# A change to a kernel

A Trainium2 kernel in Tile. Each change is traced through the code before it is run; then its result is given, and at the end why.

## The inputs

From the reference program:

~~~python
D_MODEL = 1024
BATCH = 1
SEQ = 512
DEPTH = 2
EPS = 1e-6
ROPE_THETA = 10000.0
D_FF = 2816
CONV_K = 4
BLOCK = 128
D_MIX = 2 * D_MODEL
SSD_WIDTH = D_MIX // 2
SSD_HEAD_DIM = 64
SSD_HEADS = SSD_WIDTH // SSD_HEAD_DIM
SSD_GROUPS = 2
SSD_STATE = 128
SSD_CONV_DIM = SSD_WIDTH + 2 * SSD_GROUPS * SSD_STATE
SSD_CHUNK = 128
ML_WIDTH = D_MIX - SSD_WIDTH
ML_HEADS = 4
ML_V_DIM = ML_WIDTH // ML_HEADS
ML_QK_DIM = ML_V_DIM // 2
ML_CHUNK = 128
HY_SPLITS = (SSD_WIDTH, SSD_CONV_DIM, SSD_HEADS, ML_HEADS * ML_QK_DIM, ML_HEADS * ML_QK_DIM,
             ML_WIDTH, ML_WIDTH, ML_HEADS, ML_HEADS)
HY_IN = sum(HY_SPLITS)
ATT_HEAD_DIM = 64
ATT_HEADS = D_MODEL // ATT_HEAD_DIM
IDX_HEADS = ATT_HEADS // 2
IDX_DIM = ATT_HEAD_DIM
TOPK_MAX = 256
SA_SPLITS = (ATT_HEADS * ATT_HEAD_DIM, ATT_HEAD_DIM, ATT_HEAD_DIM, IDX_HEADS * IDX_DIM, IDX_DIM, IDX_HEADS)
SA_IN = sum(SA_SPLITS)
N_EVEN = (DEPTH + 1) // 2
N_ODD = DEPTH // 2
~~~

The reference program's inputs, by name, type and shape:

~~~text
x: float32 [1, 512, 1024]
positions: int32 [1, 512]
ffn_norm: float32 [2, 2, 1024]
ffn_w_gate: float32 [2, 2, 1024, 2816]
ffn_w_up: float32 [2, 2, 1024, 2816]
ffn_w_down: float32 [2, 2, 2816, 1024]
mix_norm: float32 [2, 1024]
hy_w_in: float32 [1, 1024, 5656]
hy_conv_w: float32 [1, 4, 1536]
hy_conv_b: float32 [1, 1536]
hy_dt_bias: float32 [1, 16]
hy_a_log: float32 [1, 16]
hy_d_skip: float32 [1, 16]
hy_ssd_norm: float32 [1, 1024]
hy_igate_bias: float32 [1, 4]
hy_fgate_bias: float32 [1, 4]
hy_mlstm_norm: float32 [1, 1024]
hy_w_out: float32 [1, 2048, 1024]
sa_w_in: float32 [1, 1024, 1736]
sa_q_norm: float32 [1, 64]
sa_k_norm: float32 [1, 64]
sa_w_out: float32 [1, 1024, 1024]
~~~

## The kernel

This version passes the check below. Parts that the changes do not touch are left out, as marked.

~~~python
import functools
import math
from contextlib import ExitStack
from itertools import chain
import concourse.bass as bass
import concourse.tile as tile
from concourse import mybir
from concourse.masks import make_identity
F32 = mybir.dt.float32
F32R = mybir.dt.float32r
AF = mybir.ActivationFunctionType
ALU = mybir.AluOpType
AX = mybir.AxisListType
P = 128
T = 512
NB = T // P
D = 1024
KC = D // P
# ... lines 19 to 24 left out
NOTCAUSAL, TAKEN = -3.0e38, -3.4e38
# ... lines 26 to 65 left out
        n, before = len(self.steps), set()
# ... lines 67 to 91 left out
        after = [[] for _ in range(n)]
# ... lines 93 to 167 left out
class Trunk:
# ... lines 169 to 181 left out
    def split(self, hi, lo, src, eng="act"):
        nc = self.nc
        if eng == "act":
            nc.scalar.activation(hi, src, AF.Copy)
        else:
            nc.vector.tensor_copy(hi, src)
        return nc.vector.tensor_tensor(lo, src, hi.bitcast(F32), op=ALU.subtract)
    def ring(self, which):
        r = self.rings[which]
        r[0] += 1
        i = (r[0] - 1) % len(r[1])
        return i, r[1][i]
    def raw(self, src, n, w):
        raw = self.ring("raw")[1][:, 0 : n * w].rearrange("p (n w) -> p n w", w=w)
        self.nc.sync.dma_start(raw, src)
        return raw
    def form(self, raw):
        nc = self.nc
        _, n, w = raw.shape
        f = self.ring("any")[1][:, :, 0 : n * w].rearrange("p i (n w) -> p i n w", w=w)
        if self.stage == "mix0" and self.summing:
            nc.scalar.activation(f[:, 1], raw, AF.Copy, scale=-1.0)
            nc.gpsimd.dma_start(f[:, 1], raw, accum_op=ALU.add)
            nc.scalar.activation(f[:, 0], raw, AF.Copy)
        else:
            self.split(f[:, 0], f[:, 1], raw)
        return f[:, 0], f[:, 1]
# ... lines 209 to 214 stand in the diff
        mm(out, l[0], r[0], start=start, stop=False)
        mm(out, l[0], r[1], start=False, stop=False)
        mm(out, l[1], r[0], start=False, stop=stop)
    def gemm_feat(self, ps, w, m):
        for k in range(KC):
            hi, lo = (x[:, k % 4, m * P : (m + 1) * P] for x in w[k // 4])
            self.mm3(ps, (hi, lo), (self.xg[0][k], self.xg[1][k]), k == 0, k == KC - 1)
    def setup(self):
        nc, a = self.nc, self.a
        consts = self.consts
        self.ident, self.ones, self.par, self.triu, self.last = (consts[:, i] for i in range(5))
        self.mhalf = consts[:, 7, 16 : 16 + NB]
        make_identity(nc, self.ident)
        nc.vector.memset(self.mhalf, -0.5)
        nc.vector.memset(self.ones, 1.0)
        self.ones1 = self.ones[:, 0:1]
        self.params(0, 48, ((0, 32, "ffn_norm", "l i (c p) -> (l i c) p"), (32, 48, "mix_norm", "l (c p) -> (l c) p")))
    def params(self, lo, hi, parts):
        nc = self.nc
        rows = self.tmp.tile([P, P], F32, name="prow", tag="t1")
        for r0, r1, name, form in parts:
            nc.scalar.dma_start(rows[r0 - lo : r1 - lo], self.a[name].rearrange(form, p=P))
        pt = self.aux("ptpar", (P,))
        nc.tensor.transpose(pt[:, 0 : hi - lo], rows[0 : hi - lo], self.ident[0 : hi - lo, 0 : hi - lo])
        nc.vector.tensor_copy(self.par[:, lo:hi], pt[:, 0 : hi - lo])
    def setup_hybrid(self):
# ... lines 241 to 245 left out
        nc.gpsimd.affine_select(
            out=self.triu, in_=self.ones, pattern=[[1, P]], base=0, channel_multiplier=-1, compare_op=ALU.is_ge, fill=0.0
        )
        nc.gpsimd.affine_select(
            out=self.last, in_=self.ones, pattern=[[0, P]], base=-(P - 1), channel_multiplier=1, compare_op=ALU.is_ge,
            fill=0.0,
# ... lines 252 to 256 left out
    def load_x(self, which, ahead):
# ... lines 258 to 267 left out
        part, (ms, rcol) = self.cols[:, 1], (self.cols[:, 0, i] for i in range(2))
# ... lines 269 to 275 left out
        self.vtt(4, lambda: ms, lambda: part[:, 0], lambda: part[:, 1], ALU.add, ["ms"], ["part"])
        self.v(4, lambda: nc.vector.tensor_scalar(ms, ms, 1.0 / D, EPS, op0=ALU.mult, op1=ALU.add), ["ms"], ["ms"])
        self.p(64, lambda: nc.gpsimd.tensor_tensor(rcol, ms, self.mhalf, op=ALU.pow), ["ms"], ["rcol"])
# ... lines 279 to 294 left out
    def split_gain(self, hi, lo, src, g):
        nc = self.nc
        nc.scalar.activation(hi, src, AF.Copy, scale=g)
        return nc.vector.scalar_tensor_tensor(lo, src, g, hi.bitcast(F32), op0=ALU.mult, op1=ALU.subtract)
# ... lines 299 to 324 left out
    def rms_col(self, ssq, n):
# ... lines 326 to 328 left out
        ms, rcol = (self.cols[:, self.turn, i] for i in range(2))
        self.turn = 1 - self.turn
        nc.vector.tensor_scalar(ms, ps[:, 0:NB], 1.0 / n, EPS, op0=ALU.mult, op1=ALU.add)
        nc.gpsimd.tensor_tensor(rcol, ms, self.mhalf, op=ALU.pow)
        return rcol
    def rows_of(self, cols, name="prow"):
        n = cols.shape[-1]
        pr = self.aux(name, (n, P))
        for b in range(n):
            self.nc.tensor.transpose(pr[:, b], cols[:, b : b + 1].to_broadcast([P, P]), self.ident)
        return pr
    ROOMS = dict(rows=(0, 512, 1024), ce=(1536, 2048, 2560), xd=(3072, 4096), st=(5120,), btok=(6144,), cbs=(6400,), v=(6656,),
                 mrows=(0, 512), qs=(1536, 2048), ktok=(3072, 3584), hst=(5120,), kept=(1024, 2560, 4096, 4608))
# ... lines 342 to 351 left out
    def spread(self, cols, n, name):
# ... lines 353 to 355 left out
        rows = self.gsm.tile([NB * n, P], F32, name="spread", tag=name)
        nc.vector.tensor_copy(rows, pt[0 : NB * n])
        out = self.dram.tile([NB, n, P], F32, name=name, tag=name)
        nc.sync.dma_start(out.rearrange("b n p -> (b n) p"), rows)
        return out
    def rows_from(self, src, kind):
        rows = self.room(kind, 4, P)
        self.nc.sync.dma_start(rows, src.rearrange("n p -> (n p)").partition_broadcast(P).rearrange("q (n p) -> q n p", p=P))
        return rows
    def settle(self):
        nc = self.nc
        if self.pending == 2:
            self.rcol = self.rms_col([x() for x, _ in self.ssqs], D)
        if self.pending == 1:
            nc.scalar.activation(self.rrow, self.rows_of(self.rcol).rearrange("p a b -> p (a b)"), AF.Copy)
        self.pending = max(self.pending - 1, 0)
    A11, A12, A22, S1, S2, S3, S4 = range(7)
# ... lines 373 to 383 left out
    def parts(self, n, hi, lo, src, hik, lok, srck):
        nc = self.nc
        self.s(n, lambda: nc.scalar.activation(hi(), src(), AF.Copy), srck, hik)
        self.v(
            n, lambda: nc.vector.tensor_tensor(lo(), src(), hi().bitcast(F32), op=ALU.subtract), srck + hik, lok
        )
    def block(self, src, par):
# ... lines 391 to 393 left out
        rows = src.rearrange("(q two p) n -> two p q n", two=2, p=P)[par]
        self.plan.add("sync", 1.7, lambda: self.nc.sync.dma_start(raw, rows), (), [("raw", i)], 3.2)
        return i, raw
    def made(self, block, summed=False):
        i, raw = block
        _, n, w = raw.shape
        j, f = self.ring("any")
        f = f[:, :, 0 : n * w].rearrange("p i (n w) -> p i n w", w=w)
        self.both(lambda: f, [("f", j, 0)], [("f", j, 1)], raw, [("raw", i)], summed)
        return j, f
    def both(self, f, hik, lok, raw, rawk, summed):
        nc = self.nc
        n = math.prod(raw.shape[1:])
        if summed:
            self.s(n, lambda: nc.scalar.activation(f()[:, 1], raw, AF.Copy, scale=-1.0), rawk, lok)
            self.plan.add("gpsimd", 0.85, lambda: nc.gpsimd.dma_start(f()[:, 1], raw, accum_op=ALU.add), rawk + lok, lok, 5.5)
            self.s(n, lambda: nc.scalar.activation(f()[:, 0], raw, AF.Copy), rawk, hik)
# ... lines 411 to 415 left out
    def forms(self, t, tk):
# ... lines 417 to 419 left out
        tt = lambda o, x, y, op: self.vtt(
            H, lambda: t()[:, o], lambda: t()[:, x], lambda: t()[:, y], op, [tk(o)], [tk(x), tk(y)]
        )
# ... lines 423 to 430 left out
        tt(5, 4, 0, ALU.subtract)
        split(3, 5, slice(4, 6))
        tt(6, 0, 1, ALU.subtract)
        tt(7, 2, 5, ALU.subtract)
# ... lines 435 to 440 left out
    def xforms(self, q0, tiles):
# ... lines 442 to 458 left out
        tt = lambda o, x, y, op: self.vtt(T, block[o], block[x], block[y], op, bk[o], bk[x] + bk[y])
        split(self.A11, 0)
        tt(4, 1, 3, ALU.add)
        split(self.S1, 4)
        tt(5, 4, 0, ALU.subtract)
        split(self.S2, 5)
        split(self.A12, 2)
        tt(6, 0, 1, ALU.subtract)
        split(self.S3, 6)
        tt(7, 2, 5, ALU.subtract)
        split(self.S4, 7)
        split(self.A22, 3)
# ... lines 471 to 481 left out
    def seven(self, raws, xf, late, kept, evac):
        nc = self.nc
        b11, b21, b12, b22 = raws
# ... lines 485 to 488 left out
        def mul(ps, block, form, start, summed=False, f=None, ss=(0, 1)):
            j, f = made = f or self.made(block, summed)
            ps, psk = ps
            for s in ss:
                col = slice(s * P, (s + 1) * P)
                for q in range(nq):
                    self.times(
                        ps, psk, s, (j, lambda q=q, col=col: (f[:, 0, q, col], f[:, 1, q, col])),
                        lambda q=q: xf[q][0](form), xf[q][1](form), start and q == 0, q == nq - 1, not start, H, 0.355,
                    )
            return made
        def keep(to, ps):
            (to, tok), (ps, psk) = to, ps
            self.s(T, lambda: nc.scalar.activation(to(), ps()[:, :, 0:H], AF.Copy), [(*psk, 0), (*psk, 1)], tok)
        def less(o, x, y):
            n = nq * 256
            self.vtt(n, lambda: o[1], lambda: x[1], lambda: y[1], ALU.subtract, [("raw", o[0])],
                     [("raw", x[0]), ("raw", y[0])])
            return o
        A, D = self.pair("pA", "pA"), self.pair("pD", "pB")
        mul(A, b11, self.A11, True)
        keep(kept[0], A)
        if late:
            B = self.pair("pB", "pB")
            mul(B, b21, self.A12, True, True)
            c11(B, kept[0])
            mul(D, less(b11, b12, b11), self.S1, True)
            keep(kept[2], D)
            mul(A, less(t2, b22, b11), self.S2, False)
            keep(kept[1], A)
            f22 = mul(D, b22, self.S4, False, True, ss=(0,))
            mul(A, less(b12, b22, b12), self.S3, False)
            c22(A, kept[2])
            mul(D, b22, self.S4, False, f=f22, ss=(1,))
            c12(D, kept[1])
        else:
            mul(D, less(b11, b12, b11), self.S1, True)
            keep(kept[2], D)
            mul(A, less(t2, b22, b11), self.S2, False)
            keep(kept[1], A)
            B = self.pair("pB", "pB")
            mul(B, b21, self.A12, True, True)
            c11(B, kept[0])
            mul(A, less(b12, b22, b12), self.S3, False)
            c22(A, kept[2])
            mul(D, b22, self.S4, False, True)
            c12(D, kept[1])
        mul(A, less(t2, b21, t2), self.A22, False)
        c21(A, None)
# ... lines 538 to 559 left out
    def unit(self, raws, stream, late, summed):
# ... lines 561 to 563 left out
        for qs in ((0, 1), (2, 3)):
            for i in range(4):
# ... lines 566 to 568 left out
                if len(f) < 4:
                    f.append(self.made(raws[i], i >= summed))
                j, b = f[i]
                for s in range(2):
                    col = slice(s * P, (s + 1) * P)
                    for q in qs:
# ... lines 575 to 580 left out
                if 2 * qs[0] + i in ((2, 4) if late else (1, 3)):
# ... lines 582 to 586 left out
        r = lambda: rrow.unsqueeze(1).to_broadcast([P, 2, T])
# ... lines 588 to 594 left out
    def settle_later(self):
        nc = self.nc
        if self.pending == 2:
            ps = Lazy(lambda: self.aux("pssq", (T,)))
            ms, rcol = (self.cols[:, self.turn, i] for i in range(2))
# ... lines 600 to 602 left out
            self.v(4, lambda: nc.vector.tensor_scalar(ms, ps()[:, 0:NB], 1.0 / D, EPS, op0=ALU.mult, op1=ALU.add),
                   ["pssq"], ["ms"])
            self.p(64, lambda: nc.gpsimd.tensor_tensor(rcol, ms, self.mhalf, op=ALU.pow), ["ms"], ["rcol"])
        if self.pending == 1:
            rcol, rows = self.rcol, []
            self.t(0.4, lambda: rows.append(self.rows_of(rcol)), ["rcol"], ["prow"])
            self.s(T, lambda: nc.scalar.activation(self.rrow, rows[0].rearrange("p a b -> p (a b)"), AF.Copy),
                   ["prow"], ["rrow"])
        self.pending = max(self.pending - 1, 0)
    def prep_later(self, which, k, last, squares=True, half=None):
# ... lines 613 to 629 left out
        for j in (k, k + 1):
# ... lines 631 to 633 left out
            self.s(n, lambda hi=hi, x=x, g=g: nc.scalar.activation(hi(), x, AF.Copy, scale=g), self.xk(j, halves), hik)
            def low(hi=hi, lo=lo, x=x, g=g, j=j):
                ins = nc.vector.scalar_tensor_tensor(lo(), x, g, hi().bitcast(F32), op0=ALU.mult, op1=ALU.subtract)
# ... lines 637 to 653 left out
    def ffn(self, l, i, nxt, first=(), stream=iter(())):
# ... lines 655 to 658 left out
        for u0, u1 in GROUPS:
            hid = []
            for u in range(u0, u1):
                col = slice(u * 256, u * 256 + 256)
                raws = first if first and not u else [self.block(w[:, col], par) for w in (wg, wu) for par in range(2)]
                if u < EIGHT:
                    made = self.unit(raws, stream, bool(first) and not u, 3 * (1 - u) if first else 4)
                    next(made)
                    xf += self.xforms(2 * u, tiles)
                    t, tk = next(made)
# ... lines 669 to 703 left out
    def store_later(self, dp):
        nc = self.nc
        for b in range(0, NB, 2):
# ... lines 707 to 716 left out
            rows = self.out[0, b * P : (b + 2) * P, dp * 256 : (dp + 1) * 256].rearrange("(b p) n -> p b n", p=P)
            pk, ok = [("pot", dp, b)], [("sq", b // 2)]
            self.t(0.5, turn, self.xk(2 * dp, (b // 2,)) + self.xk(2 * dp + 1, (b // 2,)), pk)
            self.s(T, lambda ot=ot, pt=pt: nc.scalar.activation(ot(), pt(), AF.Copy), pk, ok)
            self.plan.add("sync", 1.0, lambda ot=ot, rows=rows: nc.sync.dma_start(rows, ot()), ok, (), 2.0)
    def project(self, w, hid, scale, nxt, cuts, group=1):
        nc = self.nc
        first, last = cuts[0][0], cuts[-1][1] - 1
        for d0 in range(0, 4, group):
# ... lines 726 to 736 left out
            for dp in dps:
                for m in range(2):
                    k = 2 * dp + m
                    if scale == 1.0:
                        nc.vector.tensor_tensor(self.xT[:, k], po[dp, m], self.xT[:, k], op=ALU.add)
                    else:
                        nc.vector.scalar_tensor_tensor(
                            self.xT[:, k], po[dp, m], scale, self.xT[:, k], op0=ALU.mult, op1=ALU.add
                        )
                if nxt is None:
                    self.store(dp)
                else:
                    self.prep(nxt, 2 * dp)
    def store(self, dp):
        nc = self.nc
        for b in range(0, NB, 2):
            pt = self.aux("pot", (2, 256))
            for bb in range(2):
                for m in range(2):
                    nc.tensor.transpose(
                        pt[:, bb, m * P : (m + 1) * P],
                        self.xT[:, 2 * dp + m, (b + bb) * P : (b + bb + 1) * P],
                        self.ident,
                    )
            ot = self.tmp.tile([P, 2, 256], F32, name="ot", tag="t1")
            nc.vector.tensor_copy(ot, pt)
            nc.sync.dma_start(
                self.out[0, b * P : (b + 2) * P, dp * 256 : (dp + 1) * 256].rearrange("(b p) n -> p b n", p=P), ot
            )
    def hybrid(self, nxt):
        nc, a = self.nc, self.a
        w = a["hy_w_in"][0]
        Z0, X0, DT0, Q0, K0, V0, O0, I0, F0 = 0, 1024, 2560, 2576, 3088, 3600, 4624, 5648, 5652
        xs = self.feat("xs", KC)
        bc = self.slot("bc")
        g = {}
# ... lines 773 to 779 stand in the diff
                W = list(self.wload(w[:, Q0 + cp * 256 : Q0 + cp * 256 + 256]))
                for m in range(2):
                    ps = self.mmps("pqk")
                    self.gemm_feat(ps, W, m)
                    self.mark = nc.vector.scalar_tensor_tensor(
# ... lines 785 to 793 stand in the diff
        def kept(dest):
            def keep(i, ps):
                act(dest(*((1, 0), (0, 1), (1, 1))[i]), ps, AF.Copy)
            def done(a, j, ps):
                if (a, j) == (1, 0):
                    act(dest(1, 0), ps, AF.Copy)
                else:
                    tt(dest(a, j), ps, dest(*((1, 0) if a + j == 0 else (a, j))), op=ALU.add)
            return keep, done
        def values():
            for t in v:
                with self.tc.issue_after(self.ready.ins):
                    nc.vector.memset(t[:, :, :, 256:257], 1.0)
            for h in (0, 2):
                yield from self.seven_now(w, V0 + h * 256, xf, True, *kept(lambda a, j, h=h: v[a][:, :, h + j, 0:256]))
            yield from self.seven_now(w, K0, xf, False, *kept(lambda a, j: k[:, 2 * j : 2 * j + 2, a * H : a * H + H]))
        weave(self.ssd(xs, bc, g), values(), 1.8)
        hid = [None] * 16
        rs = []
        def passing(use, f):
            tiles = {}
            def keep(i, ps):
                t = tiles[((0, 0), (0, 1), (1, 1))[i]] = self.room("kept", 2, H)
                act(t, ps, AF.Copy)
            def done(a, j, ps):
                if (a, j) == (1, 0):
                    t = self.room("kept", 2, H)
                    act(t, ps, f)
                else:
                    t = tiles.pop((a, j))
                    tt(t, ps, t, op=ALU.add)
                    act(t, t, f)
                use(a, j, t)
            return keep, done
# ... lines 828 to 850 left out
    def xforms_now(self, xf):
        nc = self.nc
        tt = nc.vector.tensor_tensor
        tiles = [self.part.tile([P, 2, 4, H], F32R, name="xf", tag="xf", bufs=7) for _ in range(7)]
        row = self.rrow.rearrange("p (a b) -> p a b", a=2)
        for q in range(4):
# ... lines 857 to 864 left out
            tt(t[:, 5], t[:, 4], t[:, 0], op=ALU.subtract)
            tt(t[:, 6], t[:, 0], t[:, 1], op=ALU.subtract)
            tt(t[:, 7], t[:, 2], t[:, 5], op=ALU.subtract)
            for form, i in ((self.A11, 0), (self.A12, 2), (self.A22, 3), (self.S1, 4), (self.S2, 5), (self.S3, 6), (self.S4, 7)):
                self.ready = self.split(tiles[form][:, 0, q], tiles[form][:, 1, q], t[:, i])
                if i in (3, 5, 7):
                    yield
            xf.append(lambda i, q=q: (tiles[i][:, 0, q], tiles[i][:, 1, q]))
    def seven_now(self, w, c0, xf, rows, keep, done):
        nc = self.nc
        less = lambda o, x, y: nc.vector.tensor_tensor(o, x, y, op=ALU.subtract)
        b11, b21, b12, b22 = (
            self.raw(w[:, c0 + j * 256 : c0 + j * 256 + 256].rearrange("(q two p) n -> two p q n", two=2, p=P)[par], 4, 256)
            for j in range(2) for par in range(2)
        )
        def made(block, summed=False):
            self.summing = summed
            return self.form(block)
        def mul(ps, f, form, start):
            for s in range(2):
                part = slice(s * P, (s + 1) * P)
                for q in range(4):
                    x, b = xf[q](form), (f[0][:, q], f[1][:, q])
                    l, r = (x, b) if rows else (b, x)
                    self.mm3(
                        ps[:, s, 0:H], tuple(y[:, part] for y in l), r, start and q == 0, q == 3, more=not start
                    )
            return ps[:, :, 0:H]
        pair = lambda: self.ps_two.tile([P, 2, T], F32, name="pw", tag="pA")
        A = pair()
# ... lines 895 to 901 stand in the diff
        f22 = made(b22)
        less(b22, b22, b11)
# ... lines 904 to 918 stand in the diff
        for m in range(2):
            c = 2 * cp + m
            ps = self.mmps("pxbc")
            self.gemm_feat(ps, W, m)
            self.settle()
            u = self.tmp.tile([P, T], F32, name="u", tag="e1")
            nc.vector.tensor_tensor(u, ps, self.rrow, op=ALU.mult)
            acc = self.tmp.tile([P, T], F32, name="acc", tag="e2")
            nc.gpsimd.tensor_scalar(acc, u, self.convp(3, c), self.convp(4, c), op0=ALU.mult, op1=ALU.add)
            for k in (2, 1, 0):
                d = 3 - k
                nc.vector.scalar_tensor_tensor(
                    acc[:, d:], u[:, 0 : T - d], self.convp(k, c), acc[:, d:], op0=ALU.mult, op1=ALU.add
                )
            dst = xs[c] if c < KC else bc[:, c - KC]
            nc.scalar.activation(dst, acc, AF.Silu)
            yield
    def gate(self, w, Z0, xs, hid, xf, passing):
        nc = self.nc
        act, tt = nc.scalar.activation, nc.vector.tensor_tensor
        for grp in range(2):
            ssq = self.tmp.tile([P, T], F32, name="ssq", tag="ssq", bufs=1)
            def gated(a, j, o, grp=grp, ssq=ssq):
                x, part = xs.tiles[grp][:, 2 * j : 2 * j + 2, a * H : a * H + H], ssq[:, a * H : a * H + H]
                tt(x, x, o, op=ALU.mult)
                act(o, x, AF.Square)
# ... lines 945 to 953 left out
            act(r, self.rows_of(rc).rearrange("p a b -> p (a b)"), AF.Copy)
# ... lines 955 to 960 left out
    def gates(self, w, cols, g):
# ... lines 962 to 974 left out
        nc.scalar.activation(nega, nega, AF.Exp)
# ... lines 976 to 991 left out
        tt, ts, stt = nc.vector.tensor_tensor, nc.vector.tensor_scalar, nc.vector.scalar_tensor_tensor
        x = st("gx", 24)
        tt(x, pt[:, :, 0:24], gbias.unsqueeze(1).to_broadcast([P, NB, 24]), op=ALU.add)
        ts(x[:, :, 16:20], x[:, :, 16:20], -1.0, None, op0=ALU.mult)
# ... lines 996 to 998 left out
        nc.scalar.activation(u, u, AF.Exp, scale=-1.0)
        ts(s, u, 2.0, None, op0=ALU.add)
        nc.vector.reciprocal(s, s)
        tt(s, s, u, op=ALU.mult)
        tt(z, s, s, op=ALU.mult)
        ts(p, z, 2.0 / 17, 2.0 / 15, op0=ALU.mult, op1=ALU.add)
        for n in (13, 11, 9, 7, 5, 3, 1):
            tt(p, p, z, op=ALU.mult)
            ts(p, p, 2.0 / n, None, op0=ALU.add)
        tt(p, p, s, op=ALU.mult)
        stt(p, y, 0.0, p, op0=ALU.max, op1=ALU.add)
        g["dt"] = p[:, :, 0:16]
        v = st("gv", 20)
        tt(v[:, :, 0:16], p[:, :, 0:16], nega.unsqueeze(1).to_broadcast([P, NB, 16]), op=ALU.mult)
        ts(v[:, :, 16:20], p[:, :, 16:20], -1.0, None, op0=ALU.mult)
        yield
        pc = self.aux("pcs", (NB, 20))
        nc.tensor.matmul(pc.rearrange("p a b -> p (a b)"), self.triu, v.rearrange("p a b -> p (a b)"), start=True, stop=True)
        cs = st("gcs", 20)
        nc.vector.tensor_copy(cs, pc)
        pe = self.aux("pce", (NB, 20))
        nc.tensor.matmul(pe.rearrange("p a b -> p (a b)"), self.ones, v.rearrange("p a b -> p (a b)"), start=True, stop=True)
        tot = st("gtot", 20)
        nc.vector.tensor_copy(tot, pe)
        de = st("gde", 16)
        tt(de, tot[:, :, 0:16], cs[:, :, 0:16], op=ALU.subtract)
        nc.scalar.activation(de, de, AF.Exp)
        dc = st("gdc", 16)
        nc.scalar.activation(dc, tot[:, :, 0:16], AF.Exp)
# ... lines 1028 to 1033 stand in the diff
        yield
        pr = self.aux("pur", (P,))
        nc.tensor.transpose(pr[0:16], uu.rearrange("p a b -> p (a b)"), self.ident)
        ur = self.gsm.tile([16, 2, P], F32, name="gur", tag="gur")
        nc.vector.tensor_copy(ur[:, 0], pr[0:16])
        nc.vector.tensor_tensor_scan(ur[:, 1], ur[:, 0], ur[:, 0], -3.0e38, op0=ALU.max, op1=ALU.max)
        yield
        pm = self.aux("pcm", (16,))
        nc.tensor.transpose(pm, ur[:, 1], self.ident[0:16, 0:16])
        cm = st("gcm", 4)
        nc.vector.tensor_copy(cm.rearrange("p a b -> p (a b)"), pm)
        yield
        px = self.aux("pmx", (NB, 4))
        nc.tensor.matmul(px.rearrange("p a b -> p (a b)"), self.last, cm.rearrange("p a b -> p (a b)"), start=True, stop=True)
        ms, mx, mt, aa, wk, em = (st(n, 4) for n in ("gms", "gmx", "gmt", "gaa", "gwk", "gem"))
        with self.tc.issue_after(self.mark.ins):
            nc.vector.memset(ms[:, 0], 0.0)
        for c in range(NB):
            tt(mx[:, c], px[:, c], ms[:, c], op=ALU.max)
            if c < NB - 1:
                tt(ms[:, c + 1], mx[:, c], tot[:, c, 16:20], op=ALU.add)
        tt(mt, cm, ms, op=ALU.max)
        tt(aa, ms, mx, op=ALU.subtract)
        nc.scalar.activation(aa, aa, AF.Exp)
        tt(wk, uu, mx, op=ALU.subtract)
        nc.scalar.activation(wk, wk, AF.Exp)
        tt(em, mt, cs[:, :, 16:20], op=ALU.add)
        nc.scalar.activation(em, em, AF.Exp, scale=-1.0)
        g["mrows"] = self.spread(mt.rearrange("p a b -> p (a b)"), 4, "mrows")
        g.update(u=uu, ms=ms, mt=mt, aa=aa, wk=wk, em=em)
    def ssd(self, xs, bc, g):
        nc = self.nc
        tt = nc.vector.tensor_tensor
        btok, cbs = (self.room(n, 2, P) for n in ("btok", "cbs"))
        xd = [self.room("xd", 16, 64) for _ in range(NB)]
        st = None
        def block(c):
            tok = slice(c * P, (c + 1) * P)
            for h in range(2):
                pt = self.aux("pxd", (8, 64))
                for j in range(4):
                    nc.tensor.transpose(
                        pt.rearrange("p a b -> p (a b)")[:, j * P : (j + 1) * P], xs[4 * h + j][:, tok], self.ident
                    )
                tt(xd[c][:, 8 * h : 8 * h + 8], pt,
                   g["dt"][:, c, 8 * h : 8 * h + 8].unsqueeze(2).to_broadcast([P, 8, 64]), op=ALU.mult)
# ... lines 1080 to 1086 stand in the diff
            if c:
# ... lines 1088 to 1100 stand in the diff
            return e, ce
        def outputs(c, q, e, ce):
            tok = slice(c * P, (c + 1) * P)
            xdc = xd[c]
            py = self.aux("py", (2, P))
            for j in range(4):
                hd = 4 * q + j
                o = py[(hd % 2) * 64 : (hd % 2 + 1) * 64, j // 2]
                nc.tensor.matmul(o, xdc[:, hd], e[:, j], start=True, stop=(c == 0))
                if c:
                    nc.tensor.matmul(o, st[:, hd], ce[:, j], start=False, stop=True)
            for j in range(2):
                f = 2 * q + j
                nc.vector.scalar_tensor_tensor(
                    xs[f][:, tok], xs[f][:, tok], self.dskip[:, f : f + 1], py[:, j], op0=ALU.mult, op1=ALU.add
                )
        def state(c):
            pt = self.aux("pbt", (2, P))
            for n in range(2):
                nc.tensor.transpose(pt[:, n], bc[:, n, c * P : (c + 1) * P], self.ident)
            nc.scalar.activation(btok, pt, AF.Copy)
            xe = xd[c]
            tt(xe, xe, g["de"][:, c].unsqueeze(2).to_broadcast([P, 16, 64]), op=ALU.mult)
            new = st if c else self.room("st", 16, 64)
            if c:
                tt(new, st, g["dc"][:, c].unsqueeze(2).to_broadcast([P, 16, 64]), op=ALU.mult)
# ... lines 1127 to 1134 left out
            return new
        steps = [(c, q) for c in range(NB) for q in range(4)]
        block(0)
        ahead = [decays(0, 0)]
        for i, (c, q) in enumerate(steps):
            while len(ahead) < 3 and i + len(ahead) < len(steps):
                c1, q1 = steps[i + len(ahead)]
                if not q1:
                    block(c1)
                ahead.append(decays(c1, q1))
            yield
            outputs(c, q, *ahead.pop(0))
            if q == 3 and c < NB - 1:
                st = state(c)
    def mlstm(self, q, k, v, rs, g):
        nc = self.nc
        tt = nc.vector.tensor_tensor
        ktok = [self.room("ktok", 4, P) for _ in range(NB - 1)]
        st = None
        def weights(c):
            tok = slice(c * P, (c + 1) * P)
            if c < NB - 1:
                pk = self.aux("pkt", (4, P))
                for h in range(4):
                    nc.tensor.transpose(pk[:, h], k[:, h, tok], self.ident)
                tt(ktok[c], pk, g["wk"][:, c].unsqueeze(2).to_broadcast([P, 4, P]), op=ALU.mult)
# ... lines 1161 to 1181 stand in the diff
        for c in range(NB):
            e, qs = ahead
            if c < NB - 1:
                ahead = weights(c + 1)
            yield
            vc = v[c // 2][:, c % 2]
            ev = self.gsm.tile([P, 4, 4], F32, name="gev", tag="gev", bufs=4)
            den, ss, rd, r = (ev[:, i] for i in range(4))
            for h in range(4):
                pn = self.aux("pn", (257,))
                nc.tensor.matmul(pn, e[:, h], vc[:, h], start=True, stop=(c == 0))
                if c:
                    nc.tensor.matmul(pn, qs[:, h], st[:, h], start=False, stop=True)
                nc.scalar.activation(den[:, h : h + 1], pn[:, 256:257], AF.Copy)
                sq = self.tmp.tile([P, 256], F32, name="hsq", tag="t2")
                nc.scalar.activation(sq, pn[:, 0:256], AF.Square, accum_out=ss[:, h : h + 1])
                if c < NB - 1:
                    if not c and not h:
                        st = self.room("hst", 4, 257)
                    pc = self.aux("pc", (257,))
                    nc.tensor.matmul(pc, ktok[c][:, h], vc[:, h], start=True, stop=True)
                    if c:
                        nc.vector.scalar_tensor_tensor(
                            st[:, h], st[:, h], g["aa"][:, c, h : h + 1], pc, op0=ALU.mult, op1=ALU.add
                        )
                    else:
                        nc.vector.tensor_copy(st[:, h], pc)
                nc.scalar.activation(vc[:, h, 0:256], pn[:, 0:256], AF.Copy)
# ... lines 1210 to 1227 left out
    def angles(self):
# ... lines 1229 to 1242 left out
        step(lambda: v.tensor_tensor(
            ang, pos.unsqueeze(2).to_broadcast([P, NB, 32]), inv.unsqueeze(1).to_broadcast([P, NB, 32]), op=ALU.mult
        ), ["pos", "inv"])
        for period, parts in PERIODS:
            step(lambda period=period: v.tensor_scalar(k, ang, 1.0 / period, ROUND, op0=ALU.mult, op1=ALU.add))
            step(lambda: v.tensor_scalar(k, k, ROUND, None, op0=ALU.subtract))
# ... lines 1249 to 1254 left out
    def rope_tables(self, place):
# ... lines 1256 to 1265 left out
        for i, gk in enumerate(("qgain", "kgain")):
            for j in range(2):
                self.v(256, lambda i=i, j=j: v.tensor_tensor(
                    tab(2 + 2 * i + j), tab(j), g[:, i].unsqueeze(1).to_broadcast([P, NB, 64]), op=ALU.mult
                ), [part(j), gk, ("raw", "sum")], [part(2 + 2 * i + j)])
        return tab, part
    def rope(self, x, xk, n, cos, sin, reads, t, tk):
# ... lines 1273 to 1277 left out
        self.v(n * 32, lambda: v.tensor_tensor(x()[:, :, 0:32], p1()[:, :, 0:32], p2()[:, :, 32:64], op=ALU.subtract),
# ... lines 1279 to 1281 left out
    def turned(self, tag, out, src, n, reads, writes, vector=False):
# ... lines 1283 to 1290 left out
        elif out is not None:
            self.s(n * P, lambda: nc.scalar.activation(out(), ps()[:, 0 : n * P], AF.Copy), [psk], writes)
        return ps, psk
    def twice(self, n, x, xk, t, tk):
        t = lambda t=t: t().rearrange("p (n a d) -> p n a d", a=2, d=64)
        self.s(n * P, lambda: self.nc.scalar.activation(
            t()[:, 0:n], x().unsqueeze(2).to_broadcast([P, n, 2, 64]), AF.Copy), [xk], [tk])
        return lambda i: t()[:, i].rearrange("p a d -> p (a d)"), tk
    def attention(self, nxt):
# ... lines 1300 to 1320 left out
        keep, kept = self.spot("keep", (4 * T,), 1)
# ... lines 1322 to 1327 left out
        self.p(64, lambda: nc.gpsimd.affine_select(
            out=causal, in_=causal, pattern=[[-1, P]], base=0, channel_multiplier=1, compare_op=ALU.is_ge, fill=-1.0e30
# ... lines 1330 to 1345 left out
        def scaled(jobs):
            for b, g, (ps, psk) in jobs:
                cols = slice(0 if b else KI - N1, N1 if b else KI - N1 + 64)
                self.s(cols.stop - cols.start, lambda b=b, g=g, ps=ps, cols=cols: act(
                    pr[b][0]()[:, g * N1 + cols.start : g * N1 + cols.stop], ps()[:, cols], AF.Copy, scale=rcol[:, b : b + 1]
# ... lines 1351 to 1362 left out
        def part(at, *shape):
# ... lines 1364 to 1366 left out
            return lambda: keep()[:, at : at + n].rearrange(f"p ({names}) -> p {names}", **sizes), (*kept, at + 1)
# ... lines 1368 to 1375 left out
        for b in range(NB):
# ... lines 1377 to 1379 left out
            cos, sin = (lambda b=b, i=i, n=n: tab(i)[:, b].unsqueeze(1).to_broadcast([P, n, 64]) for i in range(2))
            ri, rik = self.spot("ri", (4 * T,), 2)
            self.rope(x, xk, n, cos, sin, [tk(0), tk(1)], ri, rik)
            two, twok = self.twice(
                1, lambda t=t: t()[:, KI : KI + 64].unsqueeze(1), xk, lambda ri=ri: ri()[:, 9 * P : 10 * P], (*rik, 2)
# ... lines 1385 to 1391 left out
            for i in range(4):
# ... lines 1393 to 1398 left out
                for par in range(2):
                    h = 2 * i + par
                    rl, rk = self.spot("rl", (T,), 3)
                    self.s(n, lambda rl=rl, ps=ps, par=par, n=n: act(rl()[:, 0:n], ps[par][0]()[:, 0:n], AF.Relu, scale=IDX_SCALE),
# ... lines 1403 to 1410 left out
            self.p(64, lambda sc=sc, b=b, n=n: nc.gpsimd.affine_select(
                out=sc()[:, b * P : n], in_=sc()[:, b * P : n], pattern=[[-1, P]], base=0, channel_multiplier=1,
                compare_op=ALU.is_ge, fill=NOTCAUSAL,
# ... lines 1414 to 1418 left out
        def resident(src, extra=False):
# ... lines 1420 to 1429 left out
            j, f = self.made((i, raw), True)
            return lambda: f, [("f", j, 0), ("f", j, 1)]
        q = {}
        def queries(h, banks):
            qh, qk = self.spot("q", (NB, T), 2)
            f = [resident(w[2 * k * P : 2 * (k + 1) * P, h * T : (h + 1) * T], h and k) for k in range(4)]
            for b in range(NB):
# ... lines 1437 to 1443 left out
                self.s(T, lambda t=t, ps=ps, b=b: act(t(), ps(), AF.Copy, scale=rcol[:, b : b + 1]), [psk, "rcol"], [tkey])
        f, fk = resident(w[:, D : D + P])
# ... lines 1446 to 1449 left out
        self.s(T, lambda ps=ps: act(kvf(), ps(), AF.Copy), [psk], [kvfk])
        plan.stream = "logits"
        ps, psk = self.turned("pq", None, lambda i: kvf()[:, i * P : (i + 1) * P], NB, [kvfk], ())
        for b in range(NB):
            self.s(P, lambda b=b, ps=ps: act(kv()[:, b], ps()[:, b * P : (b + 1) * P], AF.Copy, scale=rcol[:, b : b + 1]),
# ... lines 1455 to 1461 left out
        self.v(256, lambda: v.tensor_tensor(k3(), k3(), kn().unsqueeze(2).to_broadcast([P, NB, 64]), op=ALU.mult), [kk, ksk], [kk])
# ... lines 1463 to 1474 left out
        def prepare(b, h):
# ... lines 1476 to 1484 left out
            cos, sin = (lambda i=i: tab(2 + i)[:, b].unsqueeze(1).to_broadcast([P, 8, 64]) for i in range(2))
# ... lines 1486 to 1491 left out
        def weights(b, h, qT, qk):
# ... lines 1493 to 1498 left out
            for i in range(4):
# ... lines 1500 to 1505 left out
                for par in range(2):
                    self.plan.add("vector", 0.23 + 1.07e-3 * n, lambda ps=ps, i=i, par=par: v.tensor_tensor_reduce(
                        p[par][0]()[:, i], ps[par][0]()[:, 0:n], mask[b](), scale=1.0, scalar=-3.0e38, op0=ALU.add, op1=ALU.max,
# ... lines 1509 to 1515 left out
            for par in range(2):
                t, pk = p[par]
                for i in range(4):
                    self.plan.add("scalar", 0.57 + 0.84e-3 * n, lambda t=t, i=i, par=par: act(
                        t()[:, i], t()[:, i], AF.Exp, bias=nm()[:, par, i : i + 1], scale=r()[:, par, i : i + 1],
# ... lines 1521 to 1528 left out
        def values(b, h, p):
# ... lines 1530 to 1547 left out
            self.s(T, lambda: act(oh(), po4(), AF.Copy), [pok], ohk)
            self.v(T, lambda: v.tensor_tensor(ol(), po4(), oh().bitcast(F32), op=ALU.subtract), [pok] + ohk, olk)
# ... lines 1550 to 1556 left out
        def out(half, rows, last=False):
            plan.stream = "filler"
            toks = slice(half * H, half * H + H)
            for k in range(KC):
# ... lines 1561 to 1564 left out
                for j in rows:
                    plan.later = 1e3
                    self.t(0.355, lambda ps=ps, f=f, j=j: self.mm3(
                        ps()[:, 0:H], [f()[:, i, j] for i in range(2)], [o[j // 4][half][i][0]()[:, j % 4] for i in range(2)],
                        j == rows[0], j == rows[-1],
# ... lines 1570 to 1577 left out
        heads(1)
        out(0, range(KC), True)
        heads(2)
        heads(3)
        out(1, range(4))
        out(1, range(4, KC), True)
        plan.stream = plan.floor = None
    def topk(self, sc, sk, m8, n):
        v = self.nc.vector
        for r in range(TOPK // 8):
            def turn(r=r):
                v.max(m8(r), sc())
                v.match_replace(sc(), m8(r), sc(), TAKEN)
            self.plan.add("vector", 0.38 + 2.1e-3 * n, turn, [sk], [sk])
        self.v(n, lambda: v.tensor_scalar(sc(), sc(), 0.5 * (NOTCAUSAL + TAKEN), -1.0e30, op0=ALU.is_gt, op1=ALU.mult), [sk], [sk])
    STAGES = ("ffn00", "mix0", "ffn01", "ffn10", "mix1", "ffn11")
    NORM = dict(ffn00=0, ffn01=1, ffn10=2, ffn11=3, mix0=4, mix1=5)
    def run(self, stages=STAGES):
        tc = self.tc
        with ExitStack() as ctx:
            pool = lambda n, b, **k: ctx.enter_context(tc.tile_pool(name=n, bufs=b, **k))
            PS = dict(space=bass.MemoryType.PSUM)
            self.gsm = pool("gsm", 1)
            self.res = pool("res", 1)
            self.tmp = pool("tmp", 2)
            self.big = pool("bigp", 2)
# ... lines 1604 to 1609 stand in the diff
            self.ps_att = pool("ps_att", 2, **PS)
            raw = self.res.tile([P, (NRAW + 6) * 1024 + T + 16], F32, name="raw")
            self.cols, self.turn = raw[:, T : T + 16].rearrange("p (a i n) -> p a i n", a=2, i=2), 0
            self.rrow, raw = raw[:, 0:T], raw[:, T + 16 :].rearrange("p (i n) -> p i n", n=1024)
            form = self.res.tile([P, NFORM, 2, 1024], F32R, name="form")
            self.rings = dict(raw=[0, [raw[:, i] for i in range(NRAW)]], any=[0, [form[:, i] for i in range(NFORM)]])
            self.consts = raw[:, NRAW + 4].rearrange("p (i n) -> p i n", n=P)
            self.box = raw[:, NRAW + 5]
            self.xT = raw[:, NRAW : NRAW + 4].rearrange("p a (c n) -> p (a c) n", n=T)
            self.setup()
            norms = [self.NORM[s] for s in stages] + [None]
            first = self.load_x(norms[0], [self.a[n][0, 0][:, 0:256] for n in ("ffn_w_gate", "ffn_w_up")])
            for s, nxt in zip(stages, norms[1:]):
                self.stage = s
                if s == "ffn10":
                    self.angles()
                if s.startswith("ffn"):
                    self.ffn(int(s[3]), int(s[4]), nxt, *first)
                    first = ()
                    if nxt is None or nxt == 4:
                        self.plan.issue()
                elif s == "mix0":
                    with tc.issue_after(self.plan.tail[mybir.EngineType.PE]):
                        self.setup_hybrid()
                    self.hybrid(nxt)
                else:
# ... lines 1636 to 1643 left out
def kernel(**inputs):
# ... lines 1645 to 1653 left out
    out = nc.dram_tensor("out_y", (1, T, D), F32, kind="ExternalOutput").ap()
# ... lines 1655 to 1658 left out
~~~

## The check

Each version is built for the chip and then run in the instruction-level simulator with its race detector on. The run must end, and the outputs must be finite and agree with the reference within bounds. A version can fail by a data race, a semaphore race, a deadlock, NaN or inf, wrong values, a read of memory that it has not written, or a refusal by the build. The simulator fills memory that was never written with NaN and refuses most reads of bytes that still belong to an earlier tile. Tile gives a tile its slot at its first write; tiles of one tag take their slots in the order in which the code first writes them, while other ready work may be reordered; a deadlock over slots is found when the kernel is built. The race detector takes semaphore waits and drains, with what follows from them, as order. Queue order serves between TensorE's matmuls and transposes, except in the row-tile case below; on another engine it does not order a compute instruction's write after an earlier compute instruction's read, whatever the distance. It also counts as data races, when nothing orders them, two engines on one PSUM bank and 32-partition quadrant, reads included; two matmuls from different row tiles of one tiling mode into one bank and quadrant; and two Pool instructions in which different Q7 cores both read or both write the same 16 partitions, the cores being counted from each operand's start partition. A wait on an engine's compute instruction covers its earlier compute instructions. Most reads of SBUF or PSUM bytes last written under another tensor's name are refused, padding included.

## Change 1, to the kernel above

~~~diff
--- before.py
+++ after.py
@@ -209,6 +209,7 @@
     def wload(self, src):
         n = src.shape[0] // P
         for k in range(0, n, 4):
+            self.summing = self.early and k == 4
             yield self.form(self.raw(src[k * P : (k + 4) * P].rearrange("(k p) n -> p k n", p=P), 4, 256))
     def mm3(self, out, l, r, start, stop, more=False):
         mm = functools.partial(self.nc.tensor.matmul, skip_group_check=more)
@@ -773,7 +774,6 @@
         q, k = self.slot("q"), self.slot("k")
         gates, xf = self.gates(w, ((0, DT0, 16), (16, F0, 4), (20, I0, 4)), g), []
         def early():
-            self.summing = True
             for cp in (4, 5, 0, 1, 2, 3):
                 yield from self.conv(w, X0, cp, xs, bc)
             for cp in range(2):
@@ -785,9 +785,10 @@
                         q[:, 2 * cp + m], ps, 128 ** -0.5, self.rrow, op0=ALU.mult, op1=ALU.mult
                     )
                     yield
-        early = early()
+        early, self.early = early(), True
         weave(gates, early, 1.0)
         weave(early, self.xforms_now(xf), 0.4)
+        self.early = self.summing = False
         v = self.room("v", 2, 2, 4, 257)
         v = [v[:, i] for i in range(2)]
         act, tt = nc.scalar.activation, nc.vector.tensor_tensor
@@ -895,7 +896,7 @@
         keep(0, mul(A, made(b11), self.A11, True))
         yield
         B = pair()
-        done(0, 0, mul(B, made(b21, True), self.A12, True))
+        done(0, 0, mul(B, made(b21), self.A12, True))
         yield
         less(b11, b12, b11)
         less(b12, b22, b12)
@@ -904,15 +905,17 @@
         keep(1, mul(A, made(b22), self.S2, False))
         yield
         D = pair()
-        keep(2, mul(D, made(b11, True), self.S1, True))
+        less(b21, b21, b22)
+        keep(2, mul(D, made(b11), self.S1, True))
         yield
-        done(1, 1, mul(A, made(b12, True), self.S3, False))
+        f12, f21 = made(b12, True), made(b21, True)
+        done(1, 1, mul(A, f12, self.S3, False))
         yield
         done(0, 1, mul(D, f22, self.S4, False))
         yield
-        less(b21, b21, b22)
-        done(1, 0, mul(A, made(b21, True), self.A22, False))
+        done(1, 0, mul(A, f21, self.A22, False))
         yield
+        self.summing = False
     def conv(self, w, X0, cp, xs, bc):
         nc = self.nc
         W = list(self.wload(w[:, X0 + cp * 256 : X0 + cp * 256 + 256]))
@@ -1028,6 +1031,8 @@
         dense = st("gacs", 16)
         nc.vector.tensor_copy(dense, cs[:, :, 0:16])
         g["arows"] = self.spread(dense.rearrange("p a b -> p (a b)"), 16, "arows")
+        ts(dense, dense, -1.0, None, op0=ALU.mult)
+        g["nacs"] = dense
         g.update(acs=cs[:, :, 0:16], bcs=cs[:, :, 16:20], bl=tot[:, :, 16:20], de=de, dc=dc)
         uu = st("guu", 4)
         tt(uu, x[:, :, 20:24], cs[:, :, 16:20], op=ALU.subtract)
@@ -1080,7 +1085,7 @@
             pcb = self.aux("pcb", (2, P))
             for n in range(2):
                 nc.tensor.matmul(pcb[:, n], bc[:, n, tok], bc[:, 2 + n, tok], start=True, stop=True)
-            nc.scalar.activation(cbs, pcb, AF.Copy)
+            tt(cbs, pcb, self.triu.unsqueeze(1).to_broadcast([P, 2, P]), op=ALU.mult)
         def decays(c, q):
             tok, hs, n = slice(c * P, (c + 1) * P), slice(4 * q, 4 * q + 4), q // 2
             rows = self.rows_from(g["arows"][c, hs], "rows")
@@ -1088,13 +1093,11 @@
                 ce = self.room("ce", 4, P)
                 nc.scalar.activation(ce, rows, AF.Exp)
             e = rows
-            tt(e, rows, g["acs"][:, c, hs].unsqueeze(2).to_broadcast([P, 4, P]), op=ALU.subtract)
-            nc.gpsimd.affine_select(
-                out=e, in_=e, pattern=[[0, 4], [1, P]], base=0, channel_multiplier=-1, compare_op=ALU.is_ge,
-                fill=-1.0e30,
+            for j in range(4):
+                nc.scalar.activation(e[:, j], rows[:, j], AF.Exp, bias=g["nacs"][:, c, 4 * q + j : 4 * q + j + 1])
+            nc.vector.scalar_tensor_tensor(
+                e, e, 1.0, cbs[:, n].unsqueeze(1).to_broadcast([P, 4, P]), op0=ALU.min, op1=ALU.mult
             )
-            nc.scalar.activation(e, e, AF.Exp)
-            tt(e, e, cbs[:, n].unsqueeze(1).to_broadcast([P, 4, P]), op=ALU.mult)
             if c == 0:
                 return e, None
             tt(ce, ce, bc[:, 2 + n, tok].unsqueeze(1).to_broadcast([P, 4, P]), op=ALU.mult)
@@ -1161,21 +1164,21 @@
             rows = self.rows_from(g["mrows"][c], "mrows")
             if c:
                 qs = self.room("qs", 4, P)
-                tt(qs, g["ms"][:, c].unsqueeze(2).to_broadcast([P, 4, P]), rows, op=ALU.subtract)
+                for h in range(4):
+                    nc.scalar.activation(qs[:, h], rows[:, h], AF.Exp, bias=g["ms"][:, c, h : h + 1], scale=-1.0)
             e = rows
-            tt(e, g["u"][:, c].unsqueeze(2).to_broadcast([P, 4, P]), rows, op=ALU.subtract)
             nc.gpsimd.affine_select(
                 out=e, in_=e, pattern=[[0, 4], [1, P]], base=0, channel_multiplier=-1, compare_op=ALU.is_ge,
-                fill=-1.0e30,
+                fill=1.0e30,
             )
-            nc.scalar.activation(e, e, AF.Exp)
+            for h in range(4):
+                nc.scalar.activation(e[:, h], e[:, h], AF.Exp, bias=g["u"][:, c, h : h + 1], scale=-1.0)
             pS = self.aux("pS", (4, P))
             for h in range(4):
                 nc.tensor.matmul(pS[:, h], k[:, h, tok], q[:, h, tok], start=True, stop=True)
             tt(e, e, pS, op=ALU.mult)
             if c == 0:
                 return e, None
-            nc.scalar.activation(qs, qs, AF.Exp)
             tt(qs, qs, q[:, :, tok], op=ALU.mult)
             return e, qs
         ahead = weights(0)
@@ -1604,6 +1607,7 @@
             self.part = pool("partp", 4)
             self.dram = pool("dramp", 1, space=bass.MemoryType.DRAM)
             self.plan, self.count, self.summing, self.rooms = Plan(tc), {}, False, None
+            self.early = False
             self.ps_mm = pool("ps_mm", 4, **PS)
             self.ps_aux = pool("ps_aux", 4, **PS)
             self.ps_two = pool("ps_two", 2, **PS)
~~~

### Trace

1. Hunks in order.
- `wload`: sets `self.summing` per block; selects the branch in `form` (ring "any" slots, `f[:, 0]`, `f[:, 1]`).
- `early()`: drops `self.summing = True`; `self.early` is raised before the two weaves and lowered after them.
- `seven_now`: the summed flags move; `less(b21, b21, b22)` moves up; `f12` and `f21` are formed together; `summing` is cleared at the end. Touches rings "raw" and "any".
- `gates`: `dense` (`st("gacs", 16)`) is negated in place after `spread` and kept as `g["nacs"]`.
- `block`: `cbs` becomes `pcb * triu` on VectorE.
- `decays`: subtract, mask and one Exp become four Exp with bias, then min and mult. Room "rows".
- `weights`: `qs` and `e` become per-head Exp with bias and `scale=-1.0`; the fill becomes `1.0e30`.
- `run`: `self.early = False`.

2. `summing`. `wload` of 1024 rows runs k = 0, 4; only k = 4 is summed while `self.early` holds. Is the flag defined at first use? `run` sets `self.early = False` before `self.setup()`. Both branches of `form` write `f[:, 0]` and `f[:, 1]`: the summed one gives lo = raw − rounded(raw) through the accumulating DMA, `split` gives `src - hi`. The values are the same in either branch, and `list(self.wload(...))` sets the flag and forms each block with no yield to another stream between.

3. `seven_now` values. Before `D = pair()`: b11 = b12 − b11 (T1), b12 = b22 − b12 (T3), `f22 = made(b22)` holds the original b22, then `less(b22, b22, b11)` gives T2. The moved `less(b21, b21, b22)` needs T2 in b22, which `less(b22, b22, b11)` has already written, and it needs the original b21 consumed, which `made(b21)` for A12 did earlier. b22 is not rewritten between the new and the old place, so `f21` carries the same values as before. Tile orders the write of b21 after the reads in `form`.

4. Ring "any". Number the `form` calls of one `seven_now` from 0: b11 0, b21 1, f22 2, T2 3, T1 4, f12 5, f21 6. Before the change `f22` was read by `mul(D, f22, self.S4, False)` after calls 3, 4, 5, so the passing code needs at least 4 slots. Now call 6 also comes before that read. With NFORM = 4, call 6 takes slot 6 mod 4 = 2, the slot of `f22`, and the S4 product would use T4: finite wrong values. With 5 or more slots it is untouched. NFORM is in lines left out, so this stays open. `seven` holds `f22` over only one further `made` (the S3 block), which gives no tighter bound.

5. `nacs`. `spread` reads `dense` through its left-out first lines into `pt`; the negation follows in program order and Tile orders a write after earlier reads of a tile. `ts(dense, dense, -1.0, None, op0=ALU.mult)` is a single-source VectorE op on SBUF with full overlap. The shape matches `cs[:, :, 0:16]`, [P, NB, 16]; the index `4 * q + j` runs 0 to 15, each slice a [128, 1] SBUF pointer, legal as bias. It is written in `gates`, which is woven out before `ssd` starts. `arows` keeps the positive sign.

6. `cbs`. `tt(cbs, pcb, triu…)` has one PSUM input and one SBUF input, which VectorE allows. `triu` has `pattern=[[1, P]]`, `channel_multiplier=-1`, `is_ge`: 1 where i − p ≥ 0, the same set as the removed mask. It is written in `setup_hybrid`, called before `hybrid`. `block(c1)` is traced directly before `decays(c1, 0)` and after `decays(c1 − 1, 3)`, so each decay reads its own chunk's `cbs`.

7. The exponent in `decays`. `rows[p, j, i]` is the running sum acs of head 4q + j at token i of chunk c; the bias at partition p is −acs at token p. The argument is acs[i] − acs[p]. `v[:, :, 0:16] = p * nega`, with p the softplus dt ≥ 0, and `triu` as stationary operand makes `cs` the cumulative sum within the chunk. For a decay `nega` is negative (its sign line is left out; `dc = exp(tot)` is used as the state decay), so acs falls with the token. For i ≥ p the argument is ≤ 0. For i < p it is positive: the sum of dt·|A| over tokens i+1 to p.

8. Was that half guarded before? Yes: `affine_select(... fill=-1.0e30)` ran before `activation(e, e, AF.Exp)`, so those elements became 0. Now Exp sees them unmasked. fp32 exp overflows above about 88.7. At p = 127, i = 0 the sum has 127 terms, so an average dt·|A| above 0.70 in one of 16 heads and 4 chunks overflows. The draws of A and of the dt bias are not printed. The dt input is a projection of a normalised 1024-vector plus `gbias`; with |A| of several units and dt near 0.1, for example 0.1 × 10 × 127 = 127, the bound is passed. The Trainium skill, "ScalarE activation tables: per-element evaluation and per-set limits", says that an input at or above the high threshold takes a saturation cubic; it does not give the value for exp.

9. What follows an overflow? `scalar_tensor_tensor(e, e, 1.0, cbs…, op0=ALU.min, op1=ALU.mult)` computes min(inf, 1.0) = 1.0, times `cbs` = 0 below the diagonal, giving 0. The outputs therefore stay finite and right; on the kept half min changes at most a rounding above 1. Yet the Exp has already stored inf into `e[:, j]` in SBUF, and the min reads it: an inf on the way. `ce` is unaffected, since `activation(ce, rows, AF.Exp)` reads `rows` before the in-place writes and its argument is ≤ 0.

10. `weights`. The mask now runs on `rows` itself with +1e30; Exp of (−1e30 + u) is 0, as before. On the kept half u[p] − mt[i] ≤ 0, because `mt = max(cm, ms)` and cm is the running max of `uu`. For `qs`, is `ms[p, c, h]` − mt[i] bounded? `ms` comes from `px` (the `last` matmul) and `tot` (the `ones` matmul), equal on all partitions, and mt ≥ ms, so the argument is ≤ 0. The `qs` activations read `rows` before the Pool write; Tile puts the wait there. `affine_select` has input and output on the same SBUF partitions from 0, so each Q7 core keeps its own 16.

11. Space: no new tile or PSUM tag is added.

12. Weighing. No race, illegal operand or unwritten read appears in the printed lines. Two faults remain. The unmasked Exp of step 8 follows from printed lines, holds on every schedule once one head decays by more than 88.7 across a chunk, and is first met in `decays(0, q)`; `ssd` starts with those steps beside the first `seven_now`. The ring reuse of step 4 rests on an unseen NFORM and would show only at the final comparison. The forecast is an inf written by the Exp in `decays`; a pass needs mild decays or the min to count as sufficient, and NFORM ≥ 5.

Verdict before the run: it produces NaN or inf (chance of passing: 36 in 100).

### Result

The version produced NaN or inf.

~~~text
NonfiniteError: dt.float32@rooms_4479_set+256:[[10768, 128], [1, 128]]_acted has 1465 nonfinite elements, 8.941650390625%
~~~

## Trying a fix

Steps 8 and 9 found it: the Exp output, a 128 by 128 head slice at offset 256, holds 1465 nonfinite values, 8.94 percent of 16384. The repair must bound the argument before Exp; clamping `rows` at `acs` keeps the biased Exp and the mask in `cbs`.

~~~diff
--- before.py
+++ after.py
@@ -1094,4 +1094,5 @@
                 nc.scalar.activation(ce, rows, AF.Exp)
             e = rows
+            tt(e, rows, g["acs"][:, c, hs].unsqueeze(2).to_broadcast([P, 4, P]), op=ALU.min)
             for j in range(4):
                 nc.scalar.activation(e[:, j], rows[:, j], AF.Exp, bias=g["nacs"][:, c, 4 * q + j : 4 * q + j + 1])
~~~

The clamp makes each argument min(acs[i], acs[p]) − acs[p], at most 0, so Exp stays finite. The kept half has falling acs and keeps its values; the rest is zeroed by `cbs`. The operand shapes are those of the removed subtract, `ce` reads `rows` first, and no tile is added. The main risk is step 4: a NFORM of 4 would now surface as wrong values, though that is less likely than not. Chance of passing: 83 in 100.

The patched version passed the check.

The run confirms that the clamp removes the nonfinite values; the patched version was not run on a chip. It cures the fault: every argument is at most 0 before Exp. That acs falls with the token rests on the left-out sign of `nega`. The patch gives up the VectorE instruction saved by dropping the subtract, keeps the Pool mask out, and leaves `op0=ALU.min` in the next instruction with almost nothing to do.

## Why change 1 failed

The check can fail a version on a NaN or inf, and here it applies this to an intermediate value, so a final output that comes out finite does not excuse it. Before the change `affine_select(... fill=-1.0e30)` stood in front of the Exp and kept the half with i < p from ever reaching it with a positive argument.

Likely only the checker objects: min(inf, 1.0) times a zero of `cbs` is 0. The Trainium skill, "ScalarE activation tables: per-element evaluation and per-set limits", says that an input at or above a function's high threshold takes the high saturation cubic. Any result above 1, inf included, becomes 1.0 in the min and 0 under `cbs`, so the clamp removes the inf on the way and should leave the outputs as they were. This was not run on a chip.

The trace in hindsight. Steps 7 to 9 decided it, and they hold: the Exp runs unmasked on i < p, and the min comes only after the inf is produced.

Step 7 inferred the sign of `nega`, whose sign line is left out, and step 8 guessed the size of dt·|A|; the nonfinite elements show that at least one head passes the overflow bound inside a chunk. Step 12 left open that the min might count as sufficient, and the run settles that it does not. Its "first met in `decays(0, q)`" fits the offset, but the message names no chunk.

Step 4 rested on the unseen NFORM. The patched version keeps `f12, f21 = made(b12, True), made(b21, True)` and passes, so that second fault did not show in the simulator, likely because NFORM is at least 5.

To carry over. When a causal mask is moved from before an Exp to after it, bound the exponent on the half that is discarded wherever it can pass the overflow limit: a later min followed by a multiply by zero can save the output, but the check already refuses the inf that the Exp produces.
